# A change to a kernel

A Trainium2 kernel in raw Bass. Each change is traced through the code before it is run; then its result is given, and at the end why.

## The inputs

From the reference program:

~~~python
D_MODEL = 1024
BATCH = 1
SEQ = 1024
DEPTH = 1
DEC_BATCH = 8
DEC_SEQ = 8
PAST_LEN = 2048
PAGE_SIZE = 128
GLA_HEADS = 4
GLA_DK = 128
GLA_DV = 256
GLA_RANK = 16
GLA_TAU = 16.0
GLA_CHUNK = 64
SWA_HEADS = 16
SWA_KV_HEADS = 2
SWA_GROUP = SWA_HEADS // SWA_KV_HEADS
SWA_HEAD_DIM = 64
WINDOW = 128
SWA_BLOCK = WINDOW
PEER_HEADS = 8
PEER_NKEYS = 128
PEER_N_EXPERTS = PEER_NKEYS * PEER_NKEYS
PEER_QDIM = 256
PEER_HALF = PEER_QDIM // 2
PEER_TOPK = 16
PEER_BLOCK = 256
EPS = 1e-6
GLA_QK = GLA_HEADS * GLA_DK
GLA_V = GLA_HEADS * GLA_DV
SWA_Q = SWA_HEADS * SWA_HEAD_DIM
SWA_KV = SWA_KV_HEADS * SWA_HEAD_DIM
IN_SIZES = (GLA_QK, GLA_QK, GLA_V, GLA_V, GLA_RANK, SWA_Q, SWA_KV, SWA_KV, D_MODEL, D_MODEL)
IN_WIDTH = sum(IN_SIZES)
kernel_name = "gla_swa_sink_peer_hybrid_step"
_drawn_inputs = setup_inputs
def setup_inputs(seed: int = 0) -> dict:
    key = jax.random.key(seed)
    ks = jax.random.split(key, 24)
    f32 = jnp.float32
    nrm = lambda k, shp, s: jax.random.normal(k, shp, f32) * s
    win_buf = min(WINDOW, PAST_LEN)
    return {
        "x_prompt": nrm(ks[0], (BATCH, SEQ, D_MODEL), 1.0),
        "x_sample": nrm(ks[1], (DEC_BATCH, DEC_SEQ, D_MODEL), 1.0),
        "cache_win_k": nrm(ks[2], (DEPTH, DEC_BATCH, win_buf, SWA_KV_HEADS, SWA_HEAD_DIM), 1.0),
        "cache_win_v": nrm(ks[3], (DEPTH, DEC_BATCH, win_buf, SWA_KV_HEADS, SWA_HEAD_DIM), 1.0),
        "state_gla": nrm(ks[4], (DEPTH, DEC_BATCH, GLA_HEADS, GLA_DK, GLA_DV), 1.0),
        "norm_mix": 1.0 + nrm(ks[5], (DEPTH, D_MODEL), 0.02),
        "w_in": nrm(ks[6], (DEPTH, D_MODEL, IN_WIDTH), D_MODEL ** -0.5),
        "gla_w_decay": nrm(ks[7], (DEPTH, GLA_RANK, GLA_QK), GLA_RANK ** -0.5),
        "gla_b_decay": nrm(ks[8], (DEPTH, GLA_QK), 0.1),
        "gla_norm": 1.0 + nrm(ks[9], (DEPTH, GLA_DV), 0.02),
        "swa_sinks": nrm(ks[10], (DEPTH, SWA_HEADS), 0.5),
        "w_branch_a": nrm(ks[11], (DEPTH, GLA_V, D_MODEL), GLA_V ** -0.5),
        "w_branch_b": nrm(ks[12], (DEPTH, SWA_Q, D_MODEL), SWA_Q ** -0.5),
        "w_out": nrm(ks[13], (DEPTH, D_MODEL, D_MODEL), D_MODEL ** -0.5),
        "norm_ffn": 1.0 + nrm(ks[14], (DEPTH, D_MODEL), 0.02),
        "peer_w_q": nrm(ks[15], (DEPTH, D_MODEL, PEER_HEADS * PEER_QDIM), D_MODEL ** -0.5),
        "peer_keys1": nrm(ks[16], (DEPTH, PEER_HEADS, PEER_NKEYS, PEER_HALF), PEER_HALF ** -0.5),
        "peer_keys2": nrm(ks[17], (DEPTH, PEER_HEADS, PEER_NKEYS, PEER_HALF), PEER_HALF ** -0.5),
        "peer_u": nrm(ks[18], (DEPTH, PEER_N_EXPERTS, D_MODEL), D_MODEL ** -0.5),
        "peer_v": nrm(ks[19], (DEPTH, PEER_N_EXPERTS, D_MODEL), PEER_HEADS ** -0.5),
        "norm_final": 1.0 + nrm(ks[20], (D_MODEL,), 0.02),
    }
def setup_inputs(seed=0):
    import zlib
    import numpy as np
    out = dict(_drawn_inputs(seed))
    spreads = {}
    factors = {'gla_norm': 3.549, 'swa_sinks': 8.0, 'norm_final': 8.688, 'norm_ffn': 3.212}
    for name, (base, spread) in spreads.items():
        noise = np.random.default_rng([zlib.crc32(name.encode()), seed]).standard_normal(out[name].shape)
        drawn = base * np.exp(spread * noise) if base else spread * noise
        out[name] = __import__('jax').numpy.asarray(drawn.astype(out[name].dtype))
    for name, factor in factors.items():
        out[name] = (out[name] * factor).astype(out[name].dtype)
    return out
~~~

## The kernel

This version passes the check below. Parts that the changes do not touch are left out, as marked.

~~~python
import math
from contextlib import ExitStack
import concourse.bass as bass
from concourse import mybir
F32 = mybir.dt.float32
F32R = mybir.dt.float32r
U32 = mybir.dt.uint32
ALU = mybir.AluOpType
ACT = mybir.ActivationFunctionType
AX_X = mybir.AxisListType.X
P = 128
D = 1024
KT = D // P
SEQ = 1024
SEQS = 8
STEPS = 8
NSAMP = SEQS * STEPS
TOK = SEQ + NSAMP
TILES = SEQ // P
BANK = 512
GLA_HEADS, DK, DV, RANK = 4, 128, 256, 16
# ... lines 22 to 25 left out
SWA_HEADS, KV_HEADS, HD, WINDOW = 16, 2, 64, 128
GROUP = SWA_HEADS // KV_HEADS
MASKED = -1e30
HEADS, NKEYS, HALF, TOPK = 8, 128, 128, 16
# ... lines 30 to 32 left out
def wait(eng, sem, value):
    if not isinstance(value, int) or value > 0:
        eng.wait_ge(sem, value)
class Chain:
    def __init__(self, eng, sem):
        self.eng, self.sem, self.n = eng, sem, 0
# ... lines 39 to 53 left out
WIDTH = 2 * P
SMALL = RANK + 2 * KV_HEADS * HD
KV = KV_HEADS * HD
# ... lines 57 to 63 stand in the diff
BLOCK = 3 * P
class Span:
    def __init__(self, first, count, before, base, stretch):
        self.first, self.count = first, count
        self.n = count * P
        self.blocks = self.n // BLOCK
        self.index = before.index + 1 if before else 0
        self.item0 = before.item0 + before.items if before else 0
        self.tiles0 = before.tiles0 + before.count if before else 0
        self.blocks0 = before.blocks0 + before.blocks if before else 0
        self.base, self.stretch = base, stretch
        self.chunk_item, x = [0], 12.0
        self.item_x, self.item_us = [], []
# ... lines 77 to 83 left out
        self.decay_x = x + 2.0
        for kind in KINDS:
# ... lines 86 to 93 left out
    def at(self, x):
        return self.base + self.stretch * x
    def end(self):
        return self.at(self.end_x + 4.0)
    def low_items(self):
        return range(self.count + self.blocks, self.count + 2 * self.blocks)
    def items_until(self, kind):
        return self.chunk_item[len(KINDS) - KINDS[::-1].index(kind) + 1]
    def last_item(self, c):
        return self.item0 + self.chunk_item[c + 1] - 1
def merged(*streams):
    waiting = []
    for n, stream in enumerate(streams):
        place = next(stream, None)
        if place is not None:
            waiting.append((place, n, stream))
    while waiting:
        first = min(waiting, key=lambda item: item[:2])
        waiting.remove(first)
        place = next(first[2], None)
        if place is not None:
            waiting.append((max(place, first[0]), first[1], first[2]))
GROUP_TILES = 3
FEED_TILES = ((0,), (1, 2), (3, 4, 5), (6, 7, 8))
# ... lines 118 to 121 left out
MIX_US = 80.0
SAMPLE_US = 150.0
# ... lines 124 to 132 stand in the diff
    U_RING, V_RING = 8, 8
    RING = 3
    BR_PIECES, WO_PIECES, WQ_PIECES = KT, D // WIDTH, HEADS
    PIECES = BR_PIECES + WO_PIECES + WQ_PIECES
    x_dram, u_dram, v_dram, y_dram = i_("x"), i_("u"), i_("v"), o_["y"]
    with ExitStack() as ctx:
        def sb(name, shape, dt=F32):
            return ctx.enter_context(nc.sbuf_tensor(name, shape, dt))
# ... lines 141 to 145 left out
        S = sb("S", [P, GLA_HEADS, DV])
        g_final = sb("e_g_final", [P, D])
        def shared(fill):
            room = Room()
# ... lines 150 to 166 stand in the diff
                r.w, r.wl = [], []
                for part in range(2):
                    with nc.sbuf_tensor(f"{tag}w{part}", [P, KT * SMALL], F32) as raw:
# ... lines 170 to 176 stand in the diff
        top_idx = sb("e_top_idx", [P, 2, TOPK], U32)
        top_idxf = sb("e_top_idxf", [P, 2, TOPK])
# ... lines 179 to 197 left out
        stat = sb("e_stat", [P, 8])
        xn0 = sb("e_xn0", [P, D])
        def first_fill(r, sb):
# ... lines 201 to 210 left out
            r.keys = sb("a_keys", [P, 2 * HEADS, NKEYS])
        A = shared(first_fill)
        xn = [xn0, sb("e_xn1", [P, D])]
        zw = sb("e_zw", [P, 2, QUAD, 32 * LANE + 31])
        hy = sb("e_hy", [P, D])
        yo = sb("e_yo", [P, D])
        v_ring = sb("e_v_rows", [P, V_RING, D])
        with nc.sbuf_tensor("m_low", [P, HOLD_AT], F32):
# ... lines 219 to 230 stand in the diff
            r.kk = sb("kk", [P, KV_HEADS, 2, P])
            r.vv = sb("vv", [P, 2, KV])
# ... lines 233 to 237 left out
            r.qt = sb("qt", [P, 2, P])
# ... lines 239 to 279 left out
            r.pT = sb("n_pT", [P, SEQS, P])
            r.pT_new = sb("n_pT_new", [STEPS, SEQS, P])
# ... lines 282 to 287 stand in the diff
            r.gates = sb("f_gates", [P, 2, 2, BLOCK])
            r.xn = sb("f_xn", [P, 2, D])
# ... lines 290 to 296 stand in the diff
        A.oaT, A.obT = M.oaT, M.obT
        X = pb("X", [P, D])
# ... lines 299 to 326 left out
        m_done = sem("j_m_done")
        staged = sem("j_staged")
        stored = [sem(f"j_stored{s}") for s in range(3)]
        z_done = sem("j_z_done")
# ... lines 331 to 340 stand in the diff
        gate_ready = sem("m_gate_ready")
        s_done = sem("m_s_done")
# ... lines 343 to 349 left out
        rel_ready = sem("m_rel_ready")
        ex_done = sem("m_ex_done")
        kq_ready = sem("m_kq_ready")
        sc_done = sem("m_sc_done")
        kpT_ready = sem("m_kpT_ready")
        scm_ready = sem("m_scm_ready")
        su_done = sem("m_su_done")
# ... lines 357 to 458 left out
            return q_at(g, HEADS, 0) + 14.0
        def feed_of(t):
# ... lines 461 to 467 stand in the diff
            if t == 0:
                feed_at[0] = (max(place, early.end()) + 2.0, 0.95)
        feed_at[1] = (max(place, feed_at[0][0] + feed_us(0) * feed_at[0][1]) + 4.0, 1.05)
        place = feed_at[1][0] + (feed_us(1) + 6.0) * feed_at[1][1]
        for g in range(2, FEEDS):
            stretch = (1.05, 1.25)[g - 2]
            spans.append(Span(GROUP_TILES * (g - 1), GROUP_TILES, spans[-1], place, stretch))
            place = spans[-1].end() + 8.0
            for t in MIX_PHASES[g - 1]:
                mix_at[t] = (place, stretch)
                place += MIX_US * stretch
            if g == FEEDS - 1:
                sample_at = (place + 16.0, stretch)
# ... lines 481 to 487 stand in the diff
        def mix(t, x):
            base, stretch = mix_at[t]
            return base + stretch * x
        def sample(x):
            base, stretch = sample_at
            return base + stretch * x
# ... lines 494 to 500 left out
        for g in range(1, FEEDS):
            first = (FEED_TILES[g][0] * HEADS - 2) * TOPK
# ... lines 503 to 505 left out
        def at(t, h=0, k=0.0):
            if t < LAST:
                return at_slot((t * HEADS + h) * TOPK + k)
            if t == LAST:
                return at_slot(LAST * P + (h * (TOPK // 2) + k) * 1.5)
            return at_slot(LAST * P + P * 0.75 + (h * TOPK + k) * 0.5)
# ... lines 512 to 526 left out
        def held(g, kind, i):
            return kind in TOKEN_KINDS and g.first + i < LAST
        def held_by(t, kind):
            span = spans[t // GROUP_TILES]
            return span.item0 + span.items_until(kind)
# ... lines 532 to 537 stand in the diff
            return early_ps if g.index == 0 else late_ps
        def chunk_view(buffer, c):
            width = SMALL if c == 0 else WIDTH
# ... lines 541 to 543 left out
        def x_at(g, i):
            return g.at(1.0 + 4.0 * i)
        def project_rows(sp, g, r):
            yield g.at(0.0)
            if g.index:
                after_feed(sp, g.index)
            sp.dma_start(r.g_mix[:, :], i_("g_mix").to_broadcast([P, D])).then_inc(j_consts, 16)
            sp.dma_start(r.w_decay[:, :], i_("w_decay")).then_inc(j_consts, 16)
            sp.dma_start(r.b_decay[:, :], i_("b_decay")).then_inc(j_consts, 16)
            for i in range(g.count):
                yield x_at(g, i - 2) + 4.5
                n = g.tiles0 + i
                wait(sp, j_turned, 2 * (n - 1))
                row = (g.first + i) * P
                sp.dma_start(r.x[:, i % 2, :], x_dram[row:row + P, :]).then_inc(x_in[i % 2], 16)
        def project_weights(sp, g, r):
            for c in range(CHUNKS):
                yield g.at(0.5) if c < 2 else g.at(g.item_x[g.chunk_item[c - 1] - 1] + 4.5)
                q = CHUNKS * g.index + c
                if c < 2 and g.index:
                    after_feed(sp, g.index)
                if c >= 2:
                    sp.wait_ge(m_done, g.last_item(c - 2) + 1)
                if c == 0:
                    sp.dma_start(r.w[q % 2][:, :], i_("w_small").rearrange("p k n -> p (k n)")).then_inc(w_in[q % 2], 16)
                else:
                    sp.dma_start(r.w[q % 2][:, 0:KT * WIDTH], i_("w_big")[c - 1]).then_inc(w_in[q % 2], 16)
        def project_out(sp, g, r):
            def put(n, dst, src):
                item = g.item0 + n
                sp.wait_ge(staged, item + 1)
                sp.dma_start(dst, src).then_inc(stored[item % 3], 16)
            def out_at(n):
                return g.at(g.item_x[n] + g.item_us[n] + 2.0)
            def stage(n, width):
                return r.stage[:, (g.item0 + n) % 3, 0:width]
            n = 0
            for i in range(g.count):
                yield out_at(n)
                row = (g.first + i) * P
                put(n, z_kv[row:row + P, :], stage(n, 2 * KV))
                n += 1
            for b in range(g.blocks):
                yield out_at(n)
                col = g.first * P + b * BLOCK
                put(n, z_kT[:, col:col + BLOCK], stage(n, BLOCK))
                n += 1
            n += g.blocks
            for c, kind in enumerate(KINDS):
                nth = c - KINDS.index(kind)
                if kind in TOKEN_KINDS:
                    col = TOKEN_KINDS[kind] + nth * WIDTH
                    for i in range(g.count):
                        yield out_at(n)
                        row = (g.first + i) * P
                        if not held(g, kind, i):
                            put(n, z_tok[row:row + P, col:col + WIDTH], stage(n, WIDTH))
                        n += 1
                else:
# ... lines 603 to 624 stand in the diff
                yield x_at(g, i) + 0.5
                act.wait_ge(x_in[i % 2], 16 * (x_loads(g, i) + 1))
                act.activation(r.junk[:, :], r.x[:, i % 2, :], ACT.Square, accum_out=r.stat[:, i, 0:1]).then_inc(j_sq, 1)
                yield x_at(g, i) + 1.5
                act.wait_ge(j_rt_in, n + 1)
                act.activation(r.stat[:, i, 2:3], r.stat[:, i, 1:2], ACT.Sqrt).then_inc(j_rt, 1)
        def x_loads(g, i):
            return i // 2 + sum((span.count + 1 - i % 2) // 2 for span in spans[:g.index])
# ... lines 633 to 658 left out
        def project_take(act, g, r):
            def take_at(n):
                return g.at(g.item_x[n] + g.item_us[n] + 0.5)
            def take(n, width, func, scale=1.0):
                item = g.item0 + n
                act.wait_ge(m_done, item + 1)
                wait(act, stored[item % 3], 16 * stores_before(item))
                act.activation(r.stage[:, item % 3, 0:width], ps_of(g)[item % 3][:, 0:width], func, scale=scale).then_inc(staged, 1)
# ... lines 667 to 675 left out
            for b in range(g.blocks):
                yield take_at(n)
                item = g.item0 + n
                act.wait_ge(m_done, item + 1)
                act.activation(r.low[:, b * BLOCK:(b + 1) * BLOCK], ps_of(g)[item % 3][0:RANK, 0:BLOCK], ACT.Copy).then_inc(staged, 1)
                n += 1
            for c, kind in enumerate(KINDS):
                func = {"gg": ACT.Silu, "ga": ACT.Sigmoid, "gb": ACT.Sigmoid}.get(kind, ACT.Copy)
                nth = c - KINDS.index(kind)
                for i in range(g.count if kind in TOKEN_KINDS else 2 * g.blocks):
                    yield take_at(n)
                    if held(g, kind, i):
                        item = g.item0 + n
# ... lines 689 to 703 stand in the diff
                act.wait_ge(abs_done, 3 * head + 2)
                act.activation(r.la, r.la, ACT.Ln, bias=1.0).then_inc(abs_done, 1)
        def project_norm_dve(dve, chain, g, r):
            for i in range(g.count):
# ... lines 708 to 710 left out
                dve.tensor_scalar(r.stat[:, i, 1:2], r.stat[:, i, 0:1], 1.0 / D, EPS, ALU.mult, ALU.add).then_inc(j_rt_in, 1)
# ... lines 712 to 714 left out
                if i == 0:
                    dve.wait_ge(j_consts, 48 * (g.index + 1))
                dve.scalar_tensor_tensor(out=r.x[:, i % 2, :], in0=r.x[:, i % 2, :], scalar=r.stat[:, i, 3:4],
                                         in1=r.g_mix[:, :], op0=ALU.mult, op1=ALU.mult).then_inc(j_xn, 1)
        def project_low_rows(dve, g, r):
            for i in range(g.count):
                n = g.tiles0 + i
                for c in range(2):
                    yield turn_at(g, i) + 1.5 + 0.8 * c
                    dve.wait_ge(xh_ready, 2 * n + c + 1)
                    cols = slice(i * P, (i + 1) * P)
# ... lines 726 to 735 left out
        def project_decay_dve(dve, chain, g, r):
            for j in range(GLA_HEADS):
                head = GLA_HEADS * g.index + j
                yield decay_at(g, j) + 1.5
                dve.wait_ge(j_consts, 48 * (g.index + 1))
                wait(dve, b_ready, head)
                for b in range(g.blocks):
                    dve.wait_ge(z_done, GLA_HEADS * g.blocks0 + g.blocks * j + b + 1)
                    dve.tensor_scalar(r.z[:, b * BLOCK:(b + 1) * BLOCK], z_ps[b][:, 0:BLOCK], r.b_decay[:, j:j + 1], None,
                                      ALU.add).then_inc(z_taken, 1)
                yield decay_at(g, j) + 6.0 * g.blocks * g.stretch
                dve.wait_ge(abs_done, 3 * (head + 1))
                chain.link(dve.scalar_tensor_tensor(out=r.z, in0=r.z, scalar=0.0, in1=r.la, op0=ALU.min, op1=ALU.subtract))
                yield decay_at(g, j) + 7.0 * g.blocks * g.stretch
                for i in range(g.count):
                    cols = slice(i * P, (i + 1) * P)
# ... lines 752 to 758 stand in the diff
                yield turn_at(g, i)
                pe.wait_ge(j_xn, n + 1)
# ... lines 761 to 766 left out
        def project_products(pe, g, r):
            def product(n, c, width, lhs, rhs, first, last_of_chunk):
                item, q = g.item0 + n, CHUNKS * g.index + c
                wait(pe, staged, item - 2)
                out = ps_of(g)[item % 3][:, 0:width]
                for k in range(KT):
# ... lines 773 to 777 left out
                    if k == KT - 1:
                        last.then_inc(m_done, 1)
# ... lines 780 to 813 left out
        def project_decay(pe, g, r):
            for j in range(GLA_HEADS):
                yield decay_at(g, j)
                pe.wait_ge(staged, g.item0 + g.count + 2 * g.blocks)
                pe.wait_ge(j_consts, 48 * (g.index + 1))
                pe.wait_ge(xl_ready, 2 * (g.tiles0 + g.count))
                for b in range(g.blocks):
                    done = GLA_HEADS * g.blocks0 + g.blocks * j + b
                    if j:
# ... lines 823 to 834 stand in the diff
            sp.dma_start(M.sq[:, :, :], z_feat[8:16, :, t * P:(t + 1) * P].rearrange("h p n -> p h n")).then_inc(swa_in, 16)
            for half in range(2):
# ... lines 837 to 843 left out
        def mix_phase(t):
            return [n for n, tiles in enumerate(MIX_PHASES) if t in tiles][0]
        def mix_first(t):
            return t == MIX_PHASES[mix_phase(t)][0]
        def mix_last(t):
            return t == MIX_PHASES[mix_phase(t)][-1]
        def mix_loads(sp, t):
            if mix_first(t):
# ... lines 852 to 861 stand in the diff
                sp.dma_start(M.sinks[:, :], i_("sinks").to_broadcast([P, SWA_HEADS])).then_inc(m_consts, 16)
# ... lines 863 to 870 stand in the diff
                load_values(sp, t + 1)
        def group_place(t):
            g = feed_of(t)
            i = t - FEED_TILES[g][0]
            return g, i, slice(i * P, (i + 1) * P)
        def mix_out(sp, t):
# ... lines 877 to 881 left out
            sp.dma_start(ob_cols[t].rearrange("p (k n) -> p k n", k=KT), M.obT[:, t % GROUP_TILES, :, :]).then_inc(ob_stored, 16)
        def mix_copies(sp):
            yield mix(MIX_PHASES[-1][0], 30.0)
            for dst, src in ((o_["pk"], z_kv[SEQ - WINDOW:SEQ, 0:KV]), (o_["pv"], z_kv[SEQ - WINDOW:SEQ, KV:2 * KV])):
                sp.dma_start(dst, src).then_inc(out_copied, 16)
            for dst, src, new in ((o_["sk"], i_("cache_k_rows"), 0), (o_["sv"], i_("cache_v_rows"), KV)):
                sp.dma_start(dst[:, 0:WINDOW - STEPS, :], src[:, STEPS:WINDOW, :]).then_inc(out_copied, 16)
                sp.dma_start(dst[:, WINDOW - STEPS:WINDOW, :],
                             z_kv[SEQ:TOK, new:new + KV].rearrange("(b s) c -> b s c", s=STEPS)).then_inc(out_copied, 16)
            yield mix(TILES - 1, 68.0)
            sp.wait_ge(S_ready, GLA_HEADS * TILES)
            sp.dma_start(o_["ps"].rearrange("h d e -> d h e"), S[:, :, :]).then_inc(out_copied, 16)
        def score_pair(i, j):
            return (X, O)[i % 2][:, j * BANK:j * BANK + 2 * P]
        def update(h):
            return U[:, (h % 2) * DV:(h % 2 + 1) * DV]
# ... lines 898 to 904 stand in the diff
            if h == 0 and t:
                oa_left(act, t)
            for j in range(SUBS):
                ref = M.b[:, s, h, j * SUB + SUB // 2:j * SUB + SUB // 2 + 1]
                act.activation(M.rel[:, h % 2, j, :], M.b[:, s, h, :], ACT.Exp, bias=ref, scale=-1.0)
            act.activation(M.qt[:, h % 2, :], M.qt[:, h % 2, :], ACT.Exp)
            act.activation(M.eb[:, h % 2, :], M.b[:, s, h, :], ACT.Exp)
            act.activation(M.kp[:, h % 2, :], M.b[:, s, h, :], ACT.Exp, bias=M.b[:, s, h, P - 1:P], scale=-1.0).then_inc(ex_done, 1)
        def norm_squares(act, r, t, n):
            for h in range(GLA_HEADS):
                if h == 0:
                    act.wait_ge(o_done, GLA_HEADS * (t + 1))
                act.activation(r.oa[0:n, h * DV:(h + 1) * DV], O[0:n, h * DV:(h + 1) * DV], ACT.Square,
                               accum_out=r.stat[0:n, 0, h:h + 1]).then_inc(m_sq, 1)
        def norm_root(act, r, t, n):
            act.wait_ge(m_rt_in, t + 1)
            act.activation(r.stat[0:n, 2, :], r.stat[0:n, 1, :], ACT.Sqrt).then_inc(m_rt, 1)
        def mix_act(act, t):
# ... lines 923 to 931 left out
            for h in range(GLA_HEADS):
                yield mix(t, (34.5, 42.3, 53.5, 60.0)[h])
                act.wait_ge(sc_done, GLA_HEADS * t + h + 1)
                wait(act, su_done, GLA_HEADS * t + h - 1)
# ... lines 936 to 962 left out
        def mix_turn_act(act, t):
            g, i, cols = group_place(t)
# ... lines 965 to 969 left out
        def mix_turn(pe, t):
            g, i, cols = group_place(t)
# ... lines 972 to 978 left out
        def oa_left(eng, t):
            g, i, cols = group_place(t - 1)
            if kept(g):
                eng.wait_ge(oa_turned, 2 * t)
# ... lines 983 to 999 stand in the diff
            wait(dve, o_done, i - 1)
            chain.step(dve.scalar_tensor_tensor(out=M.qt[:, h % 2, :], in0=M.qt[:, h % 2, :], scalar=EXP_CLAMP,
                                                in1=M.q[:, s, h, :], op0=ALU.min, op1=ALU.mult))
            chain.step(dve.tensor_tensor(M.qb[:, h % 2, :], M.q[:, s, h, :], M.eb[:, h % 2, :], ALU.mult))
            dve.tensor_tensor(M.kp[:, h % 2, :], M.k[:, s, h, :], M.kp[:, h % 2, :], ALU.mult).then_inc(kq_ready, 1)
        def masked(dve, t, h):
            i = GLA_HEADS * t + h
            dve.wait_ge(sc_done, i + 1)
            dve.tensor_tensor(M.scm[:, h % 2, :], X[:, h * P:(h + 1) * P], M.causal[:, :], ALU.mult).then_inc(scm_ready, 1)
        def advance(dve, t, h):
            i = GLA_HEADS * t + h
            dve.wait_ge(su_done, i + 1)
            dve.scalar_tensor_tensor(out=S[:, h, :], in0=S[:, h, :], scalar=M.eb[:, h % 2, P - 1:P],
                                     in1=update(h), op0=ALU.mult, op1=ALU.add).then_inc(S_ready, 1)
        def gate_of(r, t):
            return r.gate if t == TILES else hold[:, 1, t % GROUP_TILES, :]
        def gate_norm(dve, r, t, n):
            gate = gate_of(r, t)
            if t < TILES:
                dve.wait_ge(staged, held_by(t, "gg"))
            else:
                dve.wait_ge(vgate_in, 16)
            dve.tensor_tensor(gate[0:n, :].rearrange("p (h e) -> p h e", h=GLA_HEADS),
                              gate[0:n, :].rearrange("p (h e) -> p h e", h=GLA_HEADS),
                              r.gn[0:n, :].unsqueeze(1).to_broadcast([n, GLA_HEADS, DV]), ALU.mult).then_inc(gate_ready, 1)
        def norm_mean(dve, r, t, n):
            dve.wait_ge(m_sq, GLA_HEADS * (t + 1))
            dve.tensor_scalar(r.stat[0:n, 1, :], r.stat[0:n, 0, :], 1.0 / DV, EPS, ALU.mult, ALU.add).then_inc(m_rt_in, 1)
        def norm_out(dve, chain, r, t, n):
# ... lines 1029 to 1031 left out
            for h in range(GLA_HEADS):
                cols = slice(h * DV, (h + 1) * DV)
# ... lines 1034 to 1116 left out
        def gla_update(pe, t, h):
# ... lines 1118 to 1123 left out
            pe.matmul(update(h), M.kpT[:, h % 2, :], hold[:, 0, t % GROUP_TILES, h * DV:(h + 1) * DV], start=True, stop=True).then_inc(su_done, 1)
        def mix_pe(pe, t):
            for i in range(SWA_HEADS // 2):
# ... lines 1127 to 1136 left out
                for j in range(2):
                    half = j * HD
                    last = pe.matmul(score_pair(i, j), M.sq[half:half + HD, i, :],
                                     M.kk[half:half + HD, 2 * i // GROUP, :, :].rearrange("d a n -> d (a n)"),
                                     start=True, stop=True)
                last.then_inc(s_done, 1)
# ... lines 1143 to 1149 stand in the diff
                yield mix(t, (32.0, 41.0, 53.4, 59.6)[h])
                gla_out(pe, t, h)
# ... lines 1152 to 1186 left out
        def sample_loads(sp):
            r, cols = N_, slice(SEQ, TOK)
            yield sample(-4.0)
# ... lines 1190 to 1195 stand in the diff
            sp.dma_start(r.causal[:, :], i_("samp_causal")).then_inc(n_gla_ins, 16)
            sp.dma_start(r.seg_rows[:, :], i_("seg_rows")).then_inc(n_gla_ins, 16)
            sp.dma_start(r.v[0:NSAMP, :], z_tok[cols, 0:D]).then_inc(n_gla_ins, 16)
            for h in range(2):
                sp.dma_start(r.st[:, h, :, :], i_("state")[:, h, :, :].rearrange("b d e -> d b e")).then_inc(n_st_in, 16)
                sp.wait_ge(n_st_in, 16 * (h + 1))
            yield sample(6.0)
            for half in range(2):
                sp.dma_start(r.sq[:, half:SWA_HEADS:2, :],
                             z_feat[8:16, half * HD:(half + 1) * HD, cols].rearrange("c d n -> d c n")).then_inc(n_ins, 16)
            for g in range(KV_HEADS):
                sp.dma_start(r.kk[:, :, g, 0:WINDOW], i_("cache_kT")[:, :, g, :]).then_inc(n_ins, 16)
                sp.dma_start(r.kk[:, :, g, WINDOW:KEYS],
                             z_kT[g * HD:(g + 1) * HD, cols].rearrange("d (b s) -> d b s", s=STEPS)).then_inc(n_ins, 16)
            sp.dma_start(r.vv[:, :, :], i_("cache_v")).then_inc(n_ins, 16)
            sp.dma_start(r.v_new[:, :, :], z_kv[cols, KV:2 * KV].rearrange("(b s) c -> s b c", s=STEPS)).then_inc(n_ins, 16)
            sp.dma_start(r.mask[:, :], i_("samp_mask")).then_inc(n_ins, 16)
            sp.dma_start(r.sink[:, :], i_("sink_rows")).then_inc(n_ins, 16)
            sp.dma_start(r.gn[:, :], i_("gla_norm").to_broadcast([P, DV])).then_inc(n_ins, 16)
            sp.dma_start(r.gate[0:NSAMP, :], z_tok[cols, D:2 * D]).then_inc(vgate_in, 16)
        def sample_states(sp):
            r = N_
            for h in range(GLA_HEADS):
                yield sample(22.0 * h + 21.5)
                sp.wait_ge(S_ready, HEADS0 + SEQS * (h + 1))
                sp.dma_start(o_["ss"][:, h, :, :].rearrange("b d e -> d b e"), r.st[:, h % 2, :, :]).then_inc(n_st_out, 16)
                if h + 2 < GLA_HEADS:
                    yield sample(22.0 * h + 26.0)
                    sp.wait_ge(n_st_out, 16 * (h + 1))
                    sp.dma_start(r.st[:, h % 2, :, :], i_("state")[:, h + 2, :, :].rearrange("b d e -> d b e")).then_inc(n_st_in, 16)
            yield sample(98.0)
            sp.wait_ge(oa_ready, TILES + 1)
            for half in range(2):
                sp.dma_start(oa_rows[LAST, half * NSAMP:(half + 1) * NSAMP, :], r.oa[0:NSAMP, :]).then_inc(oa_stored, 16)
            yield sample(142.0)
            sp.wait_ge(obT_ready, 2 * TILES + 1)
            for half in range(2):
                sp.dma_start(ob_cols[LAST].rearrange("p (k n) -> p k n", k=KT)[:, :, half * NSAMP:(half + 1) * NSAMP],
                             r.obT[:, :, :]).then_inc(ob_stored, 16)
# ... lines 1235 to 1266 left out
        def sample_dve(dve, chain):
            r, N = N_, NSAMP
            def exponents(h):
                s = h % 2
                blocks = r.b[:, h, :].rearrange("p (s i) -> p s i", s=SEQS)
# ... lines 1272 to 1443 left out
        def first_keys(sp):
            yield keys_at(0)
            sp.dma_start(A.keys[:, :, :], i_("keys")).then_inc(f_consts, 16)
        def feed_gates(sp, g):
            for j in range(KT):
# ... lines 1449 to 1455 left out
                cols = slice(first_tile(g) * P, tiles_by(g) * P)
# ... lines 1457 to 1534 left out
        def feed_residual(dve, g):
            for c in range(WO_PIECES):
                for i in range(size(g)):
                    yield feed(g, wo_at(g, c, i) + 4.0)
                    item = WO_PIECES * first_tile(g) + size(g) * c + i
# ... lines 1540 to 1542 left out
                    cols = slice(c * WIDTH, (c + 1) * WIDTH)
# ... lines 1544 to 1557 left out
        def feed_turn(pe, g):
            for what in range(1 if kept(g) else 0, 2):
                for i in range(size(g)):
                    n, row = turns_before(g) + own_turns(g) * what + i, first_tile(g) + i
                    yield feed(g, norm_at(g, i) + 7.0 if what else oa_at(g, i))
                    if what:
                        pe.wait_ge(f_xn_ready, row + 1)
                        src = room(g).xn[:, row % 2, :]
                    else:
                        pe.wait_ge(oa_in[i % 2], 16 * (i // 2 + 1))
                        src = room(g).xn[:, i % 2, :]
# ... lines 1569 to 1576 left out
        def feed_branches(pe, g):
            slot = first_tile(g) % GROUP_TILES
            for j in range(KT):
                q, n = PIECES * g + j, KT * g + j
                for b in range(2):
# ... lines 1582 to 1596 left out
                    src = room(g).obT if b else room(g).oaT
# ... lines 1598 to 1602 left out
        def feed_out(pe, g):
            for c in range(WO_PIECES):
                for i in range(size(g)):
                    yield feed(g, wo_at(g, c, i))
                    item, q = WO_PIECES * first_tile(g) + size(g) * c + i, PIECES * g + BR_PIECES + c
# ... lines 1608 to 1651 left out
        def score_loads(sp):
            for q in range(HEADS * (LAST + 1) // 2):
# ... lines 1654 to 1659 left out
                sp.dma_start(sc[:, q % 2, :, :].rearrange("p h n -> p (h n)"),
                             scores[t, :, h * 2 * NKEYS:(h + 2) * 2 * NKEYS]).then_inc(sc_in[q % 2], 16)
# ... lines 1662 to 1680 left out
                sp.dma_start(y_dram[t * P:t * P + n, :], yo[0:n, :]).then_inc(y_stored, 16)
        @block.sync
# ... lines 1683 to 1691 stand in the diff
            merged(*streams, score_loads(sp), expert_rows(sp), expert_out(sp))
            sp.wait_ge(out_copied, 16 * 7)
            sp.wait_ge(n_st_out, 16 * GLA_HEADS)
            sp.wait_ge(y_stored, 16 * (LAST + 1))
        @block.gpsimd
        def _(pool):
# ... lines 1698 to 1708 left out
            def u_gather(t, h, k):
                count = P * t + h * slots(t) + k
                wait(pool, u_used, count - U_RING + 1)
                index = expert_pair[:, h, k:k + 1] if t == LAST else expert[:, t % 2, h, k:k + 1]
                pool.indirect_dma_start(u_ring[:, count % U_RING, :], None, u_dram,
                                        bass.IndirectOffsetOnAxis(ap=index, axis=0)).then_inc(u_got[count % U_RING], 16)
# ... lines 1715 to 1781 left out
        def _(act):
            act.wait_ge(made, 5)
            streams = []
# ... lines 1785 to 1934 left out
        def finish_dve(dve, chain):
            for t in range(LAST + 1):
# ... lines 1937 to 1940 left out
                for c in range(2):
                    cols = slice(c * BANK, (c + 1) * BANK)
# ... lines 1943 to 1957 left out
        def _(dve):
            chain, side = Chain(dve, vstep), Chain(dve, sstep)
            dve.wait_ge(made, 5)
            streams = []
# ... lines 1962 to 1984 left out
        def expert_sums(pe):
            for t in range(LAST + 1):
                lanes = tokens(t) // 32
                for c in range(32):
# ... lines 1989 to 1994 left out
                    first, hot_col = P * t + lanes * c, 32 * at_c + 31 - c
                    for half in range(2):
                        cols = slice(half * BANK, (half + 1) * BANK)
# ... lines 1998 to 2005 left out
        def _(pe):
            pe.wait_ge(made, 5)
            streams = []
# ... lines 2009 to 2018 left out
        def sem(name):
            if name not in named:
                named[name] = ctx.enter_context(nc.semaphore(name))
            return named[name]
        stages(nc, sem, i, o)
def stages(nc, sem, i, o):
    scratch = lambda name, shape: nc.dram_tensor(name, shape, F32, kind="Internal").ap()
    z_tok = scratch("z_tok", (ROWS, 2 * D))
    z_feat = scratch("z_feat", (32, P, ROWS))
    z_kv = scratch("z_kv", (ROWS, 2 * KV))
    z_kT = scratch("z_kT", (KV, ROWS))
    z_b = scratch("z_b", (GLA_HEADS, P, ROWS))
# ... lines 2031 to 2038 left out
def kernel(**inputs):
# ... lines 2040 to 2046 left out
    gq, gk, gv, gg, glr, sq, sk, ga, gb = 0, 512, 1024, 2048, 3072, 3088, 4112, 4368, 5392
# ... lines 2048 to 2055 left out
    first = np.concatenate([np.full((P, P), MASKED), window[:, P:]], 1)
    step = np.arange(P)[:, None] % STEPS
    late = np.arange(WINDOW + STEPS)[None, :]
# ... lines 2059 to 2097 left out
~~~

## The check

Each version is built for the chip and then run in the instruction-level simulator with its race detector on. The run must end, and the outputs must be finite and agree with the reference within bounds. A version can fail by a data race, a semaphore race, a deadlock, NaN or inf, wrong values, a read of memory that it has not written, or a refusal by the build. The simulator fills memory that was never written with NaN and refuses most reads of bytes that still belong to an earlier tile. The race detector takes semaphore waits and drains, with what follows from them, as order. Queue order serves between TensorE's matmuls and transposes, except in the row-tile case below; on another engine it does not order a compute instruction's write after an earlier compute instruction's read, whatever the distance. It also counts as data races, when nothing orders them, two engines on one PSUM bank and 32-partition quadrant, reads included; two matmuls from different row tiles of one tiling mode into one bank and quadrant; and two Pool instructions in which different Q7 cores both read or both write the same 16 partitions, the cores being counted from each operand's start partition. A wait on an engine's compute instruction covers its earlier compute instructions. Most reads of SBUF or PSUM bytes last written under another tensor's name are refused, padding included.

## Change 1, to the kernel above

~~~diff
--- before.py
+++ after.py
@@ -57,7 +57,7 @@
 LAST = TILES
 ROWS = (TILES + 1) * P
 SPLITS = 4
-KINDS = (["gq"] * 2 + ["gk"] * 2 + ["v"] * 4 + ["sq"] * 4 + ["gg"] * 4 + ["ga"] * 4 + ["gb"] * 4)
+KINDS = (["v"] * 4 + ["sq"] * 4 + ["gq"] * 2 + ["gk"] * 2 + ["gg"] * 4 + ["ga"] * 4 + ["gb"] * 4)
 TOKEN_KINDS = {"v": 0, "gg": D}
 FEATURE_KINDS = {"gq": 0, "gk": 4, "sq": 8, "ga": 16, "gb": 24}
 CHUNKS = 1 + len(KINDS)
@@ -124,9 +124,9 @@
 KEYS = WINDOW + STEPS
 PER_BANK = BANK // KEYS
 QUAD = P // 32
-LANE = 8
-PAD = 64
-HOLD_AT = 18200
+LANE = 4
+FRONT = 1168
+HOLD_AT = 19224
 FIRST_ROWS = (HEADS - 2) * TOPK
 def layer_stage(nc, sem, i_, o_, z_tok, z_feat, z_kv, z_kT, z_b, oa_rows, ob_cols, h_rows, xn_rows, scores):
     QSCALE = DK ** -0.5
@@ -150,17 +150,19 @@
             with ExitStack() as held:
                 fill(room, lambda name, shape, dt=F32: held.enter_context(nc.sbuf_tensor(name, shape, dt)))
             return room
-        def project_room(tag, n):
+        def project_room(tag, n, under_keys):
             def fill(r, sb):
+                r.stage = sb(tag + "stage", [P, 3, BLOCK])
+                r.b_decay = sb(tag + "b_decay", [P, GLA_HEADS])
+                r.stat = sb(tag + "stat", [P, n // P, 4])
+                r.g_mix = sb(tag + "g_mix", [P, D])
+                r.junk = sb(tag + "junk", [P, D], mybir.dt.bfloat16)
+                late = sb(tag + "late", [P, max(3 * n, 2 * D)])
+                r.w_decay = sb(tag + "w_decay", [RANK, GLA_HEADS * DK])
+                if under_keys:
+                    sb(tag + "spare", [P, DK * GLA_HEADS])
                 r.xh = sb(tag + "xh", [P, KT, n], F32R)
                 r.xl = sb(tag + "xl", [P, KT, n], F32R)
-                r.stage = sb(tag + "stage", [P, 3, BLOCK])
-                r.g_mix = sb(tag + "g_mix", [P, D])
-                r.junk = sb(tag + "junk", [P, D], mybir.dt.bfloat16)
-                r.w_decay = sb(tag + "w_decay", [RANK, GLA_HEADS * DK])
-                r.b_decay = sb(tag + "b_decay", [P, GLA_HEADS])
-                r.stat = sb(tag + "stat", [P, n // P, 4])
-                late = sb(tag + "late", [P, max(3 * n, 2 * D)])
                 r.x = late[:, 0:2 * D].rearrange("p (s n) -> p s n", s=2)
                 r.z, r.la, r.low = late[:, 0:n], late[:, n:2 * n], late[0:RANK, 2 * n:3 * n]
                 r.wh = sb(tag + "wh", [P, KT * SMALL], F32R)
@@ -170,7 +172,7 @@
                         r.w.append(raw)
                     r.wl.append(sb(f"{tag}wl{part}", [P, KT * SMALL], F32R))
             return shared(fill)
-        rooms = [project_room("ja_", BLOCK)]
+        rooms = [project_room("ja_", BLOCK, False)]
         u_ring = sb("e_u_rows", [P, U_RING, D])
         sc = sb("e_sc", [P, 2, 2, 2 * NKEYS])
         top_val = sb("e_top_val", [P, 2, TOPK])
@@ -219,12 +221,12 @@
             with nc.sbuf_tensor("m_hold", [P, 2, GROUP_TILES, D], F32) as raw:
                 hold = raw
         def mix_fill(r, sb):
-            sb("m_pad", [P, PAD])
+            sb("m_front", [P, FRONT])
             r.oaT = hold[:, 0, :, :].rearrange("p i (k n) -> p i k n", k=KT)
             r.obT = hold[:, 1, :, :].rearrange("p i (k n) -> p i k n", k=KT)
-            r.q = sb("q", [P, 2, GLA_HEADS, P])
-            r.k = sb("k", [P, 2, GLA_HEADS, P])
-            r.b = sb("b", [P, 2, GLA_HEADS, P])
+            r.b = sb("b", [P, GROUP_TILES, GLA_HEADS, P])
+            r.q = sb("q", [P, GROUP_TILES, GLA_HEADS, P])
+            r.k = sb("k", [P, GROUP_TILES, GLA_HEADS, P])
             r.stat = sb("p_stat", [P, 4, GLA_HEADS])
             r.gn = sb("gn", [P, DV])
             r.sq = sb("sq", [P, KT, P])
@@ -282,6 +284,7 @@
         def feed_fill(r, sb):
             r.oaT = r.xnT = M.oaT
             r.obT = M.obT
+            r.s_sb = sb("f_s_sb", [P, 2, GROUP_TILES, 2 * NKEYS])
             r.ring = sb("f_ring", [P, RING, KT * WIDTH])
             r.mT = sb("f_mT", [P, KT, BLOCK])
             r.hs = hold[:, 1, :, :]
@@ -290,7 +293,6 @@
             r.g_ffn = sb("f_g_ffn", [P, D])
             r.keys = sb("f_keys", [P, 2 * HEADS, NKEYS])
             r.q_sb = sb("f_q_sb", [P, 2, BLOCK])
-            r.s_sb = sb("f_s_sb", [P, 2, GROUP_TILES, 2 * NKEYS])
             r.stat = sb("f_stat", [P, GROUP_TILES, 4])
         M, N_ = shared(mix_fill), shared(sample_fill)
         F = shared(feed_fill)
@@ -331,10 +333,9 @@
         z_taken = sem("j_z_taken")
         abs_done = sem("j_abs")
         b_ready = sem("j_b")
-        b_stored = sem("j_b_stored")
+        qkb_stored = sem("j_qkb_stored")
         m_consts = sem("m_consts")
         zeroed = sem("m_zeroed")
-        gla_in = [sem(f"m_gla_in{s}") for s in range(2)]
         swa_in = sem("m_swa_in")
         vv_in = sem("m_vv_in")
         vgate_in = sem("m_vgate_in")
@@ -461,7 +462,7 @@
             return [g for g in range(FEEDS) if t in FEED_TILES[g]][0]
         mix_at, feed_at, spans = {}, {}, [Span(0, GROUP_TILES, None, 0.0, 1.0)]
         early = spans[0]
-        place = max(early.decay_x + 52.0, early.item_x[early.items_until("sq") - 1] + 14.0)
+        place = max(early.decay_x + 52.0, early.item_x[early.items_until("gk") - 1] + 14.0)
         for t, stretch in zip(MIX_PHASES[0], (1.3, 1.2, 1.05)):
             mix_at[t] = (place, stretch)
             place += MIX_US * stretch
@@ -481,7 +482,7 @@
                 place += 16.0 + SAMPLE_US * stretch
             feed_at[g] = (place + (4.0 if kept(g) else 10.0), stretch)
             place = feed_at[g][0] + (feed_us(g) + 6.0) * stretch
-        rooms += 2 * [project_room("jb_", BLOCK)]
+        rooms += 2 * [project_room("jb_", BLOCK, True)]
         def feed(g, x):
             base, stretch = feed_at[g]
             return base + stretch * x
@@ -532,6 +533,8 @@
         low_items = [span.item0 + n for span in spans for n in span.low_items()]
         low_items += [span.item0 + span.chunk_item[c] + i for span in spans for c, kind in enumerate(KINDS, 1)
                       for i in range(span.count) if held(span, kind, i)]
+        low_items += [span.item0 + span.chunk_item[c] + i for span in spans for c, kind in enumerate(KINDS, 1)
+                      for i in range(2 * span.blocks) if kind in ("gq", "gk")]
         def stores_before(item):
             return sum(1 for n in range(item % 3, item, 3) if n not in low_items)
         def ps_of(g):
@@ -603,22 +606,27 @@
                     for half in range(2):
                         for b in range(g.blocks):
                             yield out_at(n)
+                            if kind in ("gq", "gk"):
+                                n += 1
+                                continue
                             col = g.first * P + b * BLOCK
                             put(n, z_feat[FEATURE_KINDS[kind] + 2 * nth + half, :, col:col + BLOCK], stage(n, BLOCK))
                             n += 1
         def decay_at(g, j):
             return g.at(g.decay_x + 10.0 * g.blocks * j)
-        def project_decay_out(sp, g, r):
-            for j in range(GLA_HEADS):
-                yield decay_at(g, j) + 9.0 * g.blocks * g.stretch
-                sp.wait_ge(b_ready, GLA_HEADS * g.index + j + 1)
-                sp.dma_start(z_b[j, :, g.first * P:g.first * P + g.n], r.la).then_inc(b_stored, 16)
+        def sample_keys_out(sp):
+            g = spans[-1]
+            last = g.items_until("gk") - 1
+            yield g.at(g.item_x[last] + g.item_us[last] + 2.0)
+            sp.wait_ge(staged, g.item0 + last + 1)
+            sp.wait_ge(b_ready, GLA_HEADS * len(spans))
+            for dst, src in ((z_b[:, :, SEQ:TOK], M.b), (z_feat[4:8, :, SEQ:TOK], M.k), (z_feat[0:4, :, SEQ:TOK], M.q)):
+                sp.dma_start(dst.rearrange("h p n -> p h n"), src[:, LAST % GROUP_TILES, :, 0:NSAMP]).then_inc(qkb_stored, 16)
         def after_items(sp, g, n):
             for s in range(3):
                 sp.wait_ge(stored[s], 16 * stores_before(g.item0 + n + (s - g.item0 - n) % 3))
         def after_project(sp, g):
             after_items(sp, g, g.items)
-            sp.wait_ge(b_stored, 16 * GLA_HEADS * (g.index + 1))
         def project_norm_act(act, g, r):
             for i in range(g.count):
                 n = g.tiles0 + i
@@ -689,15 +697,23 @@
                         act.wait_ge(m_done, item + 1)
                         act.activation(hold[:, TOKEN_KINDS[kind] // D, i, nth * WIDTH:(nth + 1) * WIDTH],
                                        ps_of(g)[item % 3][:, 0:WIDTH], func).then_inc(staged, 1)
+                    elif kind in ("gq", "gk"):
+                        item, head = g.item0 + n, 2 * nth + i
+                        act.wait_ge(m_done, item + 1)
+                        if g.index:
+                            act.wait_ge(b_ready, GLA_HEADS * (g.index + 1))
+                        act.activation((M.q if kind == "gq" else M.k)[:, :, head, :],
+                                       ps_of(g)[item % 3][:, 0:BLOCK].rearrange("p (i n) -> p i n", i=GROUP_TILES), func,
+                                       scale=QSCALE if kind == "gq" else 1.0).then_inc(staged, 1)
                     else:
-                        take(n, WIDTH if kind in TOKEN_KINDS else BLOCK, func, QSCALE if kind == "gq" else 1.0)
+                        take(n, WIDTH if kind in TOKEN_KINDS else BLOCK, func)
                     n += 1
         def project_decay_act(act, g, r):
             for j in range(GLA_HEADS):
                 head = GLA_HEADS * g.index + j
                 yield decay_at(g, j) + 3.0 * g.blocks * g.stretch
                 act.wait_ge(z_taken, g.blocks * (j + 1) + GLA_HEADS * g.blocks0)
-                wait(act, b_stored, 16 * head)
+                wait(act, b_ready, head)
                 act.activation(r.la, r.z, ACT.Abs).then_inc(abs_done, 1)
                 act.wait_ge(abs_done, 3 * head + 1)
                 act.activation(r.la, r.la, ACT.Exp, scale=-1.0).then_inc(abs_done, 1)
@@ -752,7 +768,8 @@
                     kept = keep[:, 1 if g.first + i == LAST else 0, :]
                     chain.step(dve.tensor_tensor_scan(r.la[:, cols], kept, r.z[:, cols], 0.0, ALU.mult, ALU.add))
                 chain.settle()
-                dve.tensor_scalar(r.la, r.la, 1.0 / 16.0, None, ALU.mult).then_inc(b_ready, 1)
+                dve.tensor_scalar(M.b[:, :, j, :], r.la.rearrange("p (i n) -> p i n", i=GROUP_TILES), 1.0 / 16.0, None,
+                                  ALU.mult).then_inc(b_ready, 1)
         def project_turn(pe, g, r):
             for i in range(g.count):
                 n = g.tiles0 + i
@@ -823,12 +840,6 @@
                         pe.wait_ge(z_taken, done - g.blocks + 1)
                     pe.matmul(z_ps[b][:, 0:BLOCK], r.w_decay[:, j * DK:(j + 1) * DK], r.low[:, b * BLOCK:(b + 1) * BLOCK],
                               start=True, stop=True).then_inc(z_done, 1)
-        def load_gla(sp, t):
-            s = t % 2
-            wait(sp, su_done, GLA_HEADS * (t - 1))
-            cols = slice(t * P, (t + 1) * P)
-            for dst, src in ((M.b, z_b[:, :, cols]), (M.k, z_feat[4:8, :, cols]), (M.q, z_feat[0:4, :, cols])):
-                sp.dma_start(dst[:, s, :, :], src.rearrange("h p n -> p h n")).then_inc(gla_in[s], 16)
         def load_swa(sp, t):
             old, start_col, width = (1, 0, P) if t == 0 else (0, t * P - P, 2 * P)
             wait(sp, s_done, 8 * t)
@@ -852,10 +863,8 @@
                 yield mix(t, -4.0)
                 if t == 0:
                     after_items(sp, early, early.items_until("sq"))
-                    sp.wait_ge(b_stored, 16 * GLA_HEADS)
                 else:
                     after_project(sp, spans[mix_phase(t)])
-                load_gla(sp, t)
                 load_swa(sp, t)
                 sp.dma_start(M.mask[:, :, :], i_("mask")).then_inc(m_consts, 16)
                 sp.dma_start(M.causal[:, :], i_("causal")).then_inc(m_consts, 16)
@@ -863,8 +872,6 @@
                 sp.dma_start(M.gn[:, :], i_("gla_norm").to_broadcast([P, DV])).then_inc(m_consts, 16)
                 load_values(sp, t)
             if not mix_last(t):
-                yield mix(t, 10.0)
-                load_gla(sp, t + 1)
                 yield mix(t, 24.0)
                 load_swa(sp, t + 1)
                 yield mix(t, 82.0)
@@ -898,7 +905,7 @@
         def exp_at(h):
             return (4.0, 7.0, 39.5, 47.8)[h]
         def gla_exp(act, t, h):
-            i, s = GLA_HEADS * t + h, t % 2
+            i, s = GLA_HEADS * t + h, t % GROUP_TILES
             act.wait_ge(rel_ready, i + 1)
             wait(act, o_done, i - 1)
             wait(act, sc_done, i - 1)
@@ -983,17 +990,21 @@
             else:
                 eng.wait_ge(oa_stored, 16 * (i + 1))
         def exponents(dve, chain, t, h):
-            i, s = GLA_HEADS * t + h, t % 2
+            i, s = GLA_HEADS * t + h, t % GROUP_TILES
             if h == 0:
-                dve.wait_ge(gla_in[s], 48 * (t // 2 + 1))
+                dve.wait_ge(b_ready, GLA_HEADS * (t // GROUP_TILES + 1))
+                if t and mix_first(t):
+                    dve.wait_ge(m_done, spans[mix_phase(t)].last_item(CHUNKS - 1) + 1)
             wait(dve, sc_done, i - 1)
             blocks = M.b[:, s, h, :].rearrange("p (j i) -> p j i", j=SUBS)
             view = M.qt[:, h % 2, :].rearrange("p (j i) -> p j i", j=SUBS)
             dve.tensor_tensor(view, blocks, blocks[:, :, SUB // 2:SUB // 2 + 1].to_broadcast([P, SUBS, SUB]),
                               ALU.subtract).then_inc(rel_ready, 1)
         def rescale(dve, chain, t, h):
-            i, s = GLA_HEADS * t + h, t % 2
+            i, s = GLA_HEADS * t + h, t % GROUP_TILES
             dve.wait_ge(ex_done, i + 1)
+            if h == 0:
+                dve.wait_ge(staged, held_by(t, "gk"))
             chain.step(dve.scalar_tensor_tensor(out=M.rel[:, h % 2, :, :], in0=M.rel[:, h % 2, :, :], scalar=EXP_CLAMP,
                                                 in1=M.k[:, s, h, :].unsqueeze(1).to_broadcast([P, SUBS, P]),
                                                 op0=ALU.min, op1=ALU.mult))
@@ -1143,7 +1154,6 @@
             for h in range(GLA_HEADS):
                 yield mix(t, (28.0, 36.8, 45.0, 56.6)[h])
                 if h == 0:
-                    pe.wait_ge(gla_in[t % 2], 48 * (t // 2 + 1))
                     pe.wait_ge(staged, held_by(t, "v"))
                     pe.wait_ge(s_taken, 8 * (t + 1))
                 gla_scores(pe, t, h)
@@ -1190,6 +1200,7 @@
             sp.wait_ge(oa_stored, 16 * (TILES - FEED_TILES[KEPT][0]))
             sp.wait_ge(ob_stored, 16 * (TILES - FEED_TILES[KEPT][0]))
             sp.wait_ge(S_ready, HEADS0)
+            sp.wait_ge(qkb_stored, 48)
             for dst, src in ((r.b, z_b[:, :, cols]), (r.k, z_feat[4:8, :, cols]), (r.q, z_feat[0:4, :, cols])):
                 sp.dma_start(dst[:, :, :], src.rearrange("h p n -> p h n")).then_inc(n_gla_ins, 16)
             sp.dma_start(r.seg_cols[:, :, :], i_("seg_cols")).then_inc(n_gla_ins, 16)
@@ -1683,9 +1694,9 @@
         def _(sp):
             streams = []
             for g, r in zip(spans, rooms):
-                streams += [project_rows(sp, g, r), project_weights(sp, g, r), project_out(sp, g, r), project_decay_out(sp, g, r)]
+                streams += [project_rows(sp, g, r), project_weights(sp, g, r), project_out(sp, g, r)]
             streams += [mix_loads(sp, t) for t in range(TILES)] + [mix_out(sp, t) for t in range(TILES) if not kept(feed_of(t))]
-            streams += [mix_copies(sp), first_keys(sp), sample_loads(sp), sample_states(sp)]
+            streams += [sample_keys_out(sp), mix_copies(sp), first_keys(sp), sample_loads(sp), sample_states(sp)]
             for g in range(FEEDS):
                 streams += [feed_loads(sp, g), feed_gates(sp, g), feed_rows(sp, g), feed_pieces(sp, g),
                             feed_rows_out(sp, g), feed_scores_out(sp, g)]
~~~

### Trace

1. Hunks in order.
- `KINDS`: v and sq come before gq and gk.
- `LANE` 8 to 4 (`zw` width), `PAD` to `FRONT` 1168, `HOLD_AT` 18200 to 19224.
- `project_room`: new tensor order, plus a `spare` when under keys.
- `mix_fill`: `b`, `q`, `k` get three tile slots behind `m_front`.
- `feed_fill`: `s_sb` moves to the front.
- Semaphores: `b_stored` and `gla_in` go, `qkb_stored` comes.
- `place` now follows "gk". The late rooms use the spare. `low_items` gains the gq/gk items.
- `project_out` skips gq/gk. `project_decay_out` goes, `sample_keys_out` comes.
- ACT writes q/k straight into `M`, DVE writes b into `M`.
- `load_gla` and its waits go. `exponents` and `rescale` get waits on `b_ready`, `m_done` and `staged`.
- `sample_loads` waits on `qkb_stored`.

2. Layout of a late room, in floats. stage 3*384 = 1152, b_decay 4, stat 3*4 = 12, sum 1168 = `FRONT`. g_mix 1168..2192, junk (bf16) 2192..2704, late 2704..4752, w_decay 4752..5264, spare 5264..5776, xh from 5776. In `M`: b is 1536 floats, 1168..2704; q 2704..4240; k 4240..5776. So b lies over g_mix and junk, q over late, k over the tail of late, w_decay and spare. None of the three touches stage or xh. Rounding each small tensor to 32 bytes would shift the room by 32 bytes and still leave k below xh.

3. Is `M.b` written while g_mix or junk is still read? Before its write DVE waits `z_done`. PE issued that product after `xl_ready` for every tile, and DVE signals that only after the norm instruction reading `g_mix`. Junk's ACT writer precedes the root and norm steps through `j_sq` and `j_rt`. Ordered through semaphores.

4. Is `M.q` or `M.k` written over live `z`, `la`, `low` or `w_decay`? For `g.index` > 0 ACT waits `b_ready` >= 4*(index+1): 8 for span 1, 12 for span 2. The fourth increment sits on the `tensor_scalar` that reads `la`. DVE earlier waited every `z_done`, so PE has finished with `low` and `w_decay`. For span 0 the wait is absent, but room `ja_` is elsewhere. Its size is 1168+1024+512+2048+512+6144+2176+2*2176 = 17936 floats, since each `wl` reuses its `w`. The tensors between its start and `M` include u_ring 8192, v_ring 8192, sc 1024, xn0 and xn1 2048, zw 1272, hy and yo 2048: 22776. Disjoint.

5. Does span 1 overwrite `M.b/k/q` while tiles 0 to 2 use them? Every first load of the room follows `after_feed(sp, 1)`. Its body is left out. Feed 1 consumes tiles 1 and 2, whose outputs follow `o_done`. ACT's reads of `M.b` end in `ex_done`, awaited by `rescale`; reads of k and q end in `kq_ready`, ahead of the scores. The g_mix DMA now lands in `M.b`'s bytes under the same guard.

6. Is the data ready for readers? Tile 0: `exponents` waits `b_ready` >= 4, and ACT's `gla_exp` follows `rel_ready`. `rescale` at h == 0 waits `staged` through gk, which covers gq as well. Tile 4 uses slot 1 and `b_ready` >= 8; tile 7 uses slot 1 and 12. Slices match: the ACT input is [P,3,128] from 384 columns, the output `[:, :, head, :]` with head = 2*nth + i over 0..3. The DVE output has the same form. PSUM reads and SBUF fp32 writes are legal on both engines.

7. What of the waits removed with `load_gla`? On tile 3 DVE writes `M.qt` over old xh/xl/weight bytes. The new wait is `m_done` through `last_item(CHUNKS - 1)`, so all products have read them. `stage` may still be draining, but it lies under `m_front`. The SP loads of sq, mask and gn follow `after_project`, which still waits for all stored items; the gb stores imply `m_done` and `staged`. Dropping `b_stored` frees nothing: the DMA out of `la` no longer exists, and ACT now waits `b_ready` before reusing `la`. PE's removed `gla_in` wait leaves its operands guarded by the kernel's readiness semaphores, in left-out lines.

8. Counts. gq/gk items increment `staged` but not `stored`. Both project_out's skip and `low_items` drop exactly 2*blocks items per chunk, with chunk index from 1 as for the held items. `items_until("sq")` now ends after v and sq, so tile 0's load still waits for the sq stores. Slot reuse of `stage` through `stores_before` stays consistent.

9. Can ACT hang on `b_ready` before its own decay steps? The fourth head's ACT steps start at decay_x + 33; gq comes after 4*3 v items and 4*2 sq items. Each item has eight k steps, apparently with several split products, so about 20 items should take longer than that. The item times are left out. DVE's `b_ready` needs `abs_done` and `z_done`, placed near decay_x + 37. Tile 0's mix starts after both decay_x + 52 and the last gk item + 14, so DVE's `staged` wait has its ACT instructions ahead of it. No cycle appears.

10. Sample path. Tile 8 is slot 8 % 3 = 2 of span 2, while tiles 6 and 7 use slots 0 and 1. `sample_keys_out` waits `staged` and `b_ready` >= 12, then issues three DMAs, 48 increments. `sample_loads` waits for 48 before its DRAM reads and before overwriting `M`. The full count means landed data, as the Trainium skill's DMA page states. Columns SEQ:TOK are all that is read of `z_b` and of `z_feat[0:8]`.

11. Space. `zw` shrinks by 2*4*128 = 1024 floats and `HOLD_AT` rises by 1024, so `hold` does not move. The late room ends at 17936+512 = 18448 < 19224. `M` grows by 1104+1536 = 2640; its total cannot be formed from the printed lines. The feed room's printed tensors come to about 18.2k, below the mark.

12. Does moving `s_sb` break overlap? The ring is now 1536..7680. In `M` that covers b, q, k, stat, gn, sq, kk and 96 floats of vv; before, at 0..6144, it covered all of those and more. Its guard therefore had to cover them already. `s_sb` is filled late in a feed, and a new room's first loads follow `after_feed`.

13. `LANE` = 4 changes the depth of the one-hot buffer. The printed hot column 32*at_c+31-c fits a width of 159 for at_c up to 3. The lines setting `at_c` and its waits are left out; they carry the residual risk.

14. Weighing: no fault is established. The riskiest new access is ACT's write of `M.q` over `z`, `la` and `low`, closed by `act.wait_ge(b_ready, GLA_HEADS * (g.index + 1))`. The forecast is a pass, with left-out `zw` and feed guards as the doubt.

Verdict before the run: it passes the check (chance of passing: 77 in 100).

### Result

The version passed the check. It also gave the right result on a Trainium2 chip.

## Why change 1 passed

A near version failed with a data race:

~~~text
RaceCondition: Single-core race (core 0)
WRITE(qt) without proper synchronization with prior op READ(jb_xl) which is PE instruction #4200, but this WRITE is only synchronized with PE instructions through #4162.
Prior Instruction I-25571 :  PE Matmult out=[dt.float32@X_set+512:[[1024, 128], [1, 384]]] in=[dt.float32r@jb_xl_set+1536:[[3072, 128], [1, 384]], dt.float32r@jb_wh_set+1152:[[2176, 128], [1, 128]]] start_tensor_calc=False stop_tensor_calc=False tile_size=(128, 128) tile_position=(0, 0) 
[cut]
~~~

From that version to this one:

~~~diff
--- before.py
+++ after.py
@@ -994,4 +994,6 @@
             if h == 0:
                 dve.wait_ge(b_ready, GLA_HEADS * (t // GROUP_TILES + 1))
+                if t and mix_first(t):
+                    dve.wait_ge(m_done, spans[mix_phase(t)].last_item(CHUNKS - 1) + 1)
             wait(dve, sc_done, i - 1)
             blocks = M.b[:, s, h, :].rearrange("p (j i) -> p j i", j=SUBS)
~~~

The easiest place to break was the first `exponents` write of a later mix phase. `M.qt` lies over bytes of the projection room's `xl`, and the last gate products still read `xl` when the decay is finished.

Formerly `gla_in` covered this: SP issued `load_gla` only after `after_project`, whose waits include the stores of the "gb" items, and these imply `staged` and `m_done`. With b now written directly by DVE, `b_ready` shows only that the decay chain is done.

At h == 0 the near version had only that wait and the older `wait(dve, sc_done, i - 1)`, which concerns earlier heads, and its message names WRITE(qt) against READ(jb_xl) by PE #4200, with order known only through #4162. The reader takes `jb_xl_set+1536`, which is k = 4 of rows of 384, and `jb_wh_set+1152`, the second half of a 256-wide piece at k = 4, so it is a projection product.

The added `dve.wait_ge(m_done, spans[mix_phase(t)].last_item(CHUNKS - 1) + 1)` waits for the room's last product. Later DVE writes follow it on the queue. The deciding rule comes from the check and the message: a write over another engine's read needs a semaphore path from that read. Which tile hit the race is not named.

The trace in hindsight. The forecast was right. Step 7 decided it: it names `M.qt` over "old xh/xl/weight bytes" and closes it with the `m_done` wait, the line that the near version lacks. Step 14 ranks the `M.q` write as the riskiest access, while the near run broke at `qt`; the `b_ready` line it quotes does guard `M.q`.

Steps 5 and 12 rested on the left-out body of `after_feed` and on feed guards, step 7 on left-out PE waits, step 9 on left-out item times, and step 13 on the left-out setting of `at_c`. The pass settles these doubts for the simulator; the chip run gave the right result too. The total space left open in step 11 is settled by the pass.

To carry over. When a DMA load is replaced by a direct engine write and its semaphore wait goes, list what that DMA's issue had waited for. Check every later write into reused bytes against the last reader, since a "data ready" semaphore may cover only part of the old room's work.
